# A change to a kernel

A Trainium2 kernel in raw Bass. Each change is traced through the code before it is run; then its result is given, and at the end why.

## The inputs

From the reference program:

~~~python
D_MODEL = 1024
BATCH = 1
SEQ = 1024
DEPTH = 1
CHUNK = 64
D_MIX = D_MODEL
D_MLSTM = D_MIX // 2
D_POOL = D_MIX - D_MLSTM
N_MLSTM_HEADS = 4
HEAD_DIM = D_MLSTM // N_MLSTM_HEADS
POOL_WINDOWS = (2, 4, 8, 16)
N_POOL_GROUPS = len(POOL_WINDOWS)
POOL_GROUP_DIM = D_POOL // N_POOL_GROUPS
CONV_WIDTH = 4
D_FF = 4 * D_MODEL
OFF_Q = 0
OFF_K = OFF_Q + D_MLSTM
OFF_V = OFF_K + D_MLSTM
OFF_G = OFF_V + D_MLSTM
OFF_O = OFF_G + 2 * N_MLSTM_HEADS
OFF_P = OFF_O + D_MLSTM
D_IN = OFF_P + D_POOL
ALPHA = (2.0 * DEPTH) ** 0.25
BETA = (8.0 * DEPTH) ** -0.25
LN_EPS = 1e-5
_first_inputs = first_inputs
_narrow_inputs = first_inputs
N_META = 16
Q_BLOCK = 128
D_CONV = 512
CONV_WIDTH_2 = 31
N_HEADS = 8
QK_NOPE = 64
QK_ROPE = 32
V_HEAD = 64
D_ATTN = N_HEADS * V_HEAD
Q_LORA = 384
KV_LORA = 256
ROPE_THETA = 10000.0
D_MIX_2 = D_CONV + D_ATTN
D_IN_2 = 2 * D_CONV + Q_LORA + KV_LORA + QK_ROPE
D_FF_2 = 2816
FFN_CONV_WIDTH = 3
EPS = 1e-6
NEG = -1e30
D_MIX_3 = 2 * D_MODEL
def setup_inputs(seed=0):
    out = dict(first_inputs(seed))
    for name, value in second_inputs(seed + 1).items():
        if name != "x":
            out[name + "_2"] = value
    for name, value in third_inputs(seed + 2).items():
        if name != "x":
            out[name + "_3"] = value
    return out
def setup_inputs(seed=0):
    import zlib
    import numpy as np
    out = dict(_drawn_inputs(seed))
    spreads = {}
    factors = {}
    for name, (base, spread) in spreads.items():
        noise = np.random.default_rng([zlib.crc32(name.encode()), seed]).standard_normal(out[name].shape)
        drawn = base * np.exp(spread * noise) if base else spread * noise
        out[name] = __import__('jax').numpy.asarray(drawn.astype(out[name].dtype))
    for name, factor in factors.items():
        out[name] = (out[name] * factor).astype(out[name].dtype)
    return out
~~~

## The kernel

This version passes the check below. Parts that the changes do not touch are left out, as marked.

~~~python
from contextlib import ExitStack
import numpy as np
import concourse.bass as bass
from concourse import mybir
P = 128
S = 1024
D = 1024
DC = D // P
META = 16
WIDE = 1044
PITCH = 1152
F32, F32R = mybir.dt.float32, mybir.dt.float32r
ACT, ALU, AX = mybir.ActivationFunctionType, mybir.AluOpType, mybir.AxisListType
ALPHA = 2.0 ** 0.25
LN_EPS, EPS = 1e-5, 1e-6
# ... lines 16 to 49 left out
        self.key, self.first, self.width, self.cols = key, first, width, cols
        self.slot, self.freed, self.done, self.tiles = slot, (slot, freed), None, 0
class Lane:
# ... lines 53 to 58 left out
    def settle(self):
        if self.tail is not None:
            self.wait_ge(*self.tail)
# ... lines 62 to 70 left out
    def tt(self, out, a, b, op, inc=None):
        self.mark(self.e.tensor_tensor(out, a, b, op), inc)
    def ts(self, out, a, s1, s2, op0, op1, inc=None):
# ... lines 74 to 77 left out
    def stt(self, out, a, s, b, op0, op1, inc=None):
        self.mark(self.e.scalar_tensor_tensor(out, a, s, b, op0, op1), inc)
    def scan(self, out, a, b, first, op0, op1, inc=None):
        self.mark(self.e.tensor_tensor_scan(out, a, b, first, op0, op1), inc)
    def reduce(self, out, a, op, inc=None, negate=False):
        self.mark(self.e.tensor_reduce(out, a, AX.X, op, negate=negate), inc)
    def reciprocal(self, out, a, inc=None):
        self.mark(self.e.reciprocal(out, a), inc)
    def dcopy(self, out, a, inc=None):
        self.mark(self.e.tensor_copy(out, a), inc)
    def memset(self, out, value, inc=None):
        self.mark(self.e.memset(out, value), inc)
    def act(self, out, a, func, bias=0.0, scale=1.0, accum=None, inc=None):
        if accum is None:
            self.mark(self.e.activation(out, a, func, bias=bias, scale=scale), inc)
        else:
            self.mark(self.e.activation(out, a, func, bias=bias, scale=scale, accum_out=accum), inc)
    def copy(self, out, a, inc=None):
        self.mark(self.e.copy(out, a), inc)
    def mm(self, products, inc, transpose=False):
# ... lines 98 to 121 left out
class Core:
    def __init__(self, nc, ctx, dram):
# ... lines 124 to 146 left out
        self.tiny = sb("tiny", [P, 4])
        self.ps = ctx.enter_context(nc.psum_tensor("psum", [P, 8, 512], F32))
# ... lines 149 to 167 left out
    def real(self, m):
        return self.res[:, m, META:META + S]
    def claim(self, key, width, cols, parts=1):
        before = []
# ... lines 172 to 184 left out
    def product(self, t, key, chunks, hi, lo, pieces, ready, parts=1, claimed=None):
        p, before = claimed or self.claim(key, len(pieces), pieces[0][1], parts)
# ... lines 187 to 190 left out
        for i, (t0, m) in enumerate(pieces):
# ... lines 192 to 216 left out
        before = []
# ... lines 218 to 235 left out
        before = [(self.slots[at], self.slot_uses[at])]
# ... lines 237 to 256 left out
    def product_by_piece(self, t, key, chunks, hi, lo, pieces, ready, parts, bank):
        block0 = len(self.blocks)
        self.blocks += chunks
        for i, (t0, m) in enumerate(pieces):
# ... lines 261 to 273 left out
    def moving_product(self, t, key, chunks, hi, lo, starts, ready):
# ... lines 275 to 279 left out
        for n, t0 in enumerate(starts):
# ... lines 281 to 299 left out
    def cast(self, a, tiles_done):
        while self.cast_next < min(tiles_done + 3, N_TILES):
            n = self.cast_next
            a.wait_ge(self.w_landed[n % 3], 16 * (n // 3 + 1))
            if n >= 3:
                a.wait_ge(*self.tile_used[n - 3])
            a.copy(self.w_hi[n % 3][:, :, :], self.w_raw[n % 3][:, :, :], inc=self.w_rounded)
            self.cast_next += 1
    def pool(self, g):
        for n in range(N_TILES):
            g.wait_ge(self.w_landed[n % 3], 16 * (n // 3 + 1))
            g.wait_ge(self.w_rounded, n + 1)
            for i in range(4):
                b = slice(BLOCKS // 4 * i, BLOCKS // 4 * (i + 1))
                g.tt(self.w_lo[n % 3][:, b, :], self.w_raw[n % 3][:, b, :], self.w_hi[n % 3][:, b, :].bitcast(F32),
                     ALU.subtract, inc=self.w_ready)
    def load(self, d, tiles_done):
        while self.load_next < min(tiles_done + 6, N_TILES):
            n = self.load_next
            if n >= 3:
                d.wait_ge(self.w_ready, 4 * (n - 2))
# ... lines 321 to 327 stand in the diff
        v.tt(scratch, out, out, ALU.mult)
        v.settle()
        v.stt(scratch, sums, n * eps, scratch, ALU.add, ALU.mult, inc=sums_taken)
        v.settle()
        v.ts(scratch, scratch, -0.5 / n, 1.5, ALU.mult, ALU.add)
        v.settle()
        v.tt(out, out, scratch, ALU.mult, inc=inc)
        v.settle()
    def ones_of(self, view, pieces, banks):
        return [(self.ps[:, b, 0:m], self.ones[:, :], view[:, t0:t0 + m], True, True) for b, (t0, m) in zip(banks, pieces)]
class HalfNorm:
    ADDED = {0: 5, 1: 5, 4: 7, 5: 5}
    def sums(self, u):
        return sum(8 - self.ADDED.get(w, 0) for w in range(u))
    def adds(self, u):
        return sum(self.ADDED.get(w, 0) for w in range(u))
    def __init__(self, core):
        self.k = core
        s = core.s
        self.total, self.summed, self.mean = s("norm_total"), s("norm_summed"), s("norm_mean")
        self.centred, self.square, self.squares_summed = s("norm_centred"), s("norm_square"), s("norm_squares_summed")
        self.guess, self.scaled = s("norm_guess"), s("norm_scaled")
        self.added = s("norm_square_added")
# ... lines 351 to 358 left out
    def act_mean(self, a, u, mean):
        a.wait_ge(self.summed, u + 1)
        a.act(mean, self.k.ps[:, 4 + u % 2, :], ACT.Copy, scale=1.0 / D, inc=self.mean)
# ... lines 362 to 367 left out
    def act_square_of(self, a, u, k, x, total, squares):
        a.wait_ge(self.centred, 8 * u + k + 1)
        a.wait_ge(self.squares_summed, self.sums(u))
# ... lines 371 to 376 left out
    def act_square(self, a, u, k, x, squares):
        n = len(squares)
        a.wait_ge(self.centred, 8 * u + k + 1)
        a.wait_ge(self.squares_summed, self.sums(u) + max(k - n + 1, 0))
# ... lines 381 to 383 left out
        v.tt(x, x, mean, ALU.subtract, inc=self.centred)
    def act_guess(self, a, u, root, eps):
        a.wait_ge(self.squares_summed, self.sums(u + 1))
        self.k.root_guess(a, root, self.k.ps[:, 6 + u % 2, :], D, eps, self.guess)
    def dve_root(self, v, u, root, tmp, eps):
        v.wait_ge(self.guess, u + 1)
        self.k.root_newton(v, root, tmp, self.k.ps[:, 6 + u % 2, :], D, eps)
    def dve_scale(self, v, u, k, x, gain, root):
        v.stt(x, x, self.k.column(gain, k), root, ALU.mult, ALU.mult, inc=self.scaled)
# ... lines 393 to 395 left out
        v.ts(x, x, self.k.column(shift, k), None, ALU.add, None, inc=self.scaled)
class Mixer1:
# ... lines 398 to 452 left out
    def pe_first(self, t):
        k, products = self.k, []
        for key, cols in ((("gates",), [(0, OFF_G, 4), (32, OFF_G + 4, 4)]), (("q", 0), 0)):
# ... lines 456 to 461 left out
        for c in range(8):
            t.wait_ge(self.x_ready, c + 1)
            for p, tile in products:
                t.wait_ge(k.w_ready, 4 * tile + c // 2 + 1)
                w = k.w_hi[tile % 3][:, c, :], k.w_lo[tile % 3][:, c, :]
                for i, (t0, m) in enumerate(TWO):
# ... lines 468 to 489 left out
    def pe_attend(self, t, h, fill):
        k, ps = self.k, self.k.ps
        advance(fill, self.FILL[0])
        for r, row in enumerate((self.row_m, self.row_am)):
# ... lines 494 to 519 left out
        for i, (half, j, t0, w) in enumerate(self.BLOCKS_OF):
# ... lines 521 to 546 left out
        k, ps = self.k, self.k.ps
# ... lines 548 to 597 left out
    def act_prepare(self, a, h):
# ... lines 599 to 601 left out
        for i, dst in enumerate((self.q_t, self.k_t)):
# ... lines 603 to 608 left out
    def act_attend(self, a, h):
        k, ps = self.k, self.k.ps
# ... lines 611 to 614 left out
        for g in range(2):
            a.wait_ge(self.mixed, h)
            a.wait_ge(self.spread, 4 * h + 2 + g + 1)
            a.act(self.floor[:, g * 512:(g + 1) * 512], ps[:, 4 + g, :], ACT.Exp, scale=-1.0, inc=self.spread_out)
        def exp(i):
            pr = self.prob[:, (i % 2) * 512:(i % 2) * 512 + self.BLOCKS_OF[i][3]]
            a.wait_ge(self.shifted, 12 * h + i + 1)
            a.act(pr, pr, ACT.Exp, scale=-1.0, inc=self.exped)
        exp(0)
        for i, (half, *_) in enumerate(self.BLOCKS_OF):
# ... lines 625 to 634 left out
        sums = ps[:, 6:8, :]
        a.wait_ge(self.h_sum, h + 1)
        a.act(halves_of(self.floor[:, 0:S]), sums, ACT.Copy, scale=1.0 / P, inc=self.h_mean)
# ... lines 638 to 641 left out
        k.root_guess(a, halves_of(self.m_bc[:, 0:S]), sums, P, LN_EPS, self.h_guess)
        self.act_products(a, ("root", h))
    def act(self, a):
        k = self.k
        self.act_at = [0]
        k.cast(a, -2)
        for c in range(8):
            a.wait_ge(self.x_landed[c], 16)
            a.copy(k.x_hi[:, c, 0:S], k.res[:, c, 0:S], inc=self.x_rounded)
            if c == 0:
                k.cast(a, -1)
        k.cast(a, 0)
        e_row = self.work[0:4, 1, 0:S]
        self.act_products(a, "gates")
        a.wait_ge(self.size_f, 1)
        a.act(e_row, e_row, ACT.Exp, scale=-1.0)
        a.settle()
        a.wait_ge(k.ones_set, 1)
        a.act(e_row, e_row, ACT.Ln, bias=k.tiny[0:4, 2:3], inc=self.softplus)
        self.act_products(a, ("head", 0))
        self.act_prepare(a, 0)
        for h in range(H1):
            self.act_attend(a, h)
            self.act_products(a, ("head", h + 1))
            if h + 1 < H1:
                self.act_prepare(a, h + 1)
        a.wait_ge(*k.products["pool", self.POOLS[-1]].done)
        for i, c in enumerate(self.ORDER):
            if c < 4:
                a.wait_ge(self.mixed, c + 1)
                a.copy(k.x_hi[:, c, 0:S], self.mix[:, c, 0:S], inc=self.m_rounded)
            else:
                g, n = c - 4, self.POOLS.index(c - 4)
                a.wait_ge(self.pool_mm, n + 1)
                a.act(halves_of(k.x_hi[:, c, 0:S]), k.ps[:, 4 + 2 * (n % 2):6 + 2 * (n % 2), :], ACT.Copy,
                      scale=k.column("pool_scale", g), inc=self.m_rounded)
# ... lines 678 to 727 left out
    def dve_attend(self, v, h):
        k, ps = self.k, self.k.ps
# ... lines 730 to 739 left out
        for i, (half, j, t0, w) in enumerate(self.BLOCKS_OF):
# ... lines 741 to 770 left out
        k.root_newton(v, halves_of(self.m_bc[:, 0:S]), halves_of(self.prob[:, 0:S]), ps[:, 6:8, :], P, LN_EPS)
# ... lines 772 to 776 left out
    def dve(self, v):
        k, ps, work = self.k, self.k.ps, self.work
        self.dve_at = [0]
        v.memset(k.tiny[:, 0:1], LN_EPS)
        v.memset(k.tiny[:, 1:2], EPS)
        v.memset(k.tiny[:, 2:3], 1.0)
# ... lines 783 to 807 left out
        v.tt(B, i_row, A, ALU.subtract, inc=self.rows)
        v.settle()
        v.scan(M, one_row, B, 0.0, ALU.mult, ALU.max, inc=self.rows)
        v.settle()
        v.tt(AM, A, M, ALU.add, inc=self.rows)
# ... lines 813 to 821 left out
        for i, c in enumerate(self.ORDER):
# ... lines 823 to 831 left out
class Ffn1:
# ... lines 833 to 835 left out
    def __init__(self, core, mixer, norm):
        self.k, self.mixer, self.norm, s = core, mixer, norm, core.s
# ... lines 838 to 847 left out
        halves = lambda part, slot: [plain[:, part, slot, 512 * i:512 * i + 512] for i in range(2)]
        self.mean, self.root, self.root_tmp, *self.squares = halves(1, 4) + halves(1, 5) + halves(0, 4)
        self.root2b = self.total[:, 0:512]
        self.mean2, self.root2, *self.part2 = [self.tmp[:, i, 512 * j:512 * j + 512] for i in range(2) for j in range(2)]
        *self.squares2, self.root_tmp2 = [core.x_plain[:, 1, c, META + 512:META + S] for c in range(4)]
# ... lines 853 to 856 left out
        self.event = {e: i for i, e in enumerate(self.events)}
# ... lines 858 to 861 left out
        self.x2_squares = [self.part2[0], self.part2[1]] + [self.total2[:, META + 512 * i:META + 512 * i + 512] for i in range(2)]
    def sp(self, d):
# ... lines 864 to 866 left out
        for i in range(4):
            d.dma(k.res[:, 2 * i:2 * i + 2, META:META + S], dram["x"][2 * i:2 * i + 2].rearrange("k p t -> p k t"), self.x_again[i])
        k.load(d, k.at["norm 2"][0])
        d.wait_ge(*k.products["ff1", FF1 - 1, None].done)
        d.dma(k.res[:, :, 0:META], dram["meta"], self.meta)
        for i in range(2):
# ... lines 873 to 875 left out
            c0, c1 = (0, META + 512) if i == 0 else (META + 512, WIDE)
# ... lines 877 to 879 left out
    def pe_out_first(self, t):
# ... lines 881 to 889 left out
        for n, c in enumerate(self.ORDER):
# ... lines 891 to 934 left out
    def pe_project_four(self, t):
        k, ks, products = self.k, self.rows_of(7), []
        order = [(m, c) for m in range(2) for c in range(5)] + [(0, 5), (1, 5)] + [(m, c) for m in range(2, 4) for c in range(6)]
        block0, before = len(k.blocks), k.uses(0, 1)
# ... lines 939 to 942 left out
        for n, (m, c) in enumerate(order):
# ... lines 944 to 971 left out
    def pe(self, t):
# ... lines 973 to 991 left out
        halves = k.uses(0, 1, 2, 3)
        first_use = {0: halves[0:2], 1: halves[2:4]}
# ... lines 994 to 1010 left out
        t.mm([(k.ps[:, 7, 0:META], k.ones[:, :], self.part2[0][:, META * c:META * c + META], c == 0, c == 7) for c in range(8)],
# ... lines 1012 to 1059 left out
    def act_norm(self, a, u, squares, mean, root, name, eps, apply):
        i, cols = u % 2, slice(512 * (u % 2), 512 * (u % 2) + 512)
# ... lines 1062 to 1072 left out
        self.norm.act_guess(a, u, root, eps)
# ... lines 1074 to 1077 left out
    def act(self, a):
        k = self.k
        self.act_at = [len(k.finished[:k.at["mixed"][1]])]
        def apply_1(c, cols, x):
            a.act(x, x, ACT.Identity, bias=k.column("ln1_b", c))
# ... lines 1083 to 1086 left out
        for i in range(2):
            self.act_norm(a, i, self.squares, self.mean, self.root, "1", LN_EPS, apply_1)
# ... lines 1089 to 1095 left out
        for c in range(8):
            a.act(k.x_hi[:, c, 0:META], k.res[:, c, 0:META], ACT.Copy, scale=k.column("mix_norm_g_2", c), inc=self.edge_rounded)
        a.act(self.part2[0][:, 0:8 * META].rearrange("p (k t) -> p k t", k=8), k.res[:, :, 0:META], ACT.Square, inc=self.edge_square)
        self.act_products(a, "project 7")
        a.wait_ge(self.edge_summed, 1)
        a.copy(self.total2[:, 0:META], k.ps[:, 7, 0:META])
        def apply_2(half, c):
# ... lines 1103 to 1105 left out
            if half == 0:
                a.act(x, x, ACT.Identity, bias=k.column("ln2_b", c))
                a.settle()
            a.act(k.x_hi[:, c, META + cols.start:META + cols.stop], x, ACT.Copy, scale=k.column("mix_norm_g_2", c), inc=self.x2_rounded)
# ... lines 1110 to 1117 left out
        self.norm.act_guess(a, 2, self.root2, LN_EPS)
# ... lines 1119 to 1125 left out
        self.norm.act_guess(a, 3, self.root2b, LN_EPS)
# ... lines 1127 to 1168 left out
    def dve_norm(self, v, u, mean, root, tmp, name, gain, eps, split):
        i, cols = u % 2, slice(512 * (u % 2), 512 * (u % 2) + 512)
# ... lines 1171 to 1181 left out
        self.norm.dve_root(v, u, root, tmp, eps)
# ... lines 1183 to 1188 left out
    def dve(self, v):
# ... lines 1190 to 1195 left out
        for i in range(2):
            self.dve_norm(v, i, self.mean, self.root, self.root_tmp, "1", "ln1_g", LN_EPS, split_1)
# ... lines 1198 to 1203 left out
        v.memset(k.res[:, :, META + S:WIDE], 0.0)
        for x in (k.x_hi, k.x_lo):
            v.memset(x[:, :, META + S:WIDE].bitcast(F32), 0.0)
        for c in range(8):
            v.wait_ge(self.edge_rounded, c + 1)
            v.stt(k.x_lo[:, c, 0:META], k.res[:, c, 0:META], k.column("mix_norm_g_2", c), k.x_hi[:, c, 0:META].bitcast(F32),
# ... lines 1210 to 1217 left out
        def split_2(half, c):
            real = slice(META + 512 * half, META + 512 * half + 512)
# ... lines 1220 to 1229 left out
        self.norm.dve_root(v, 2, self.root2, self.root_tmp2, LN_EPS)
# ... lines 1231 to 1241 left out
        self.norm.dve_root(v, 3, self.root2b, self.root_tmp2, LN_EPS)
# ... lines 1243 to 1251 left out
CHUNKS2 = [(h, p, b) for h in range(H2) for p, (_, _, tiles) in enumerate(PIECES2) for b in range(tiles[-1] + 1)]
A_HEAD = len(CHUNKS2) // H2
class Mixer2:
# ... lines 1255 to 1260 left out
    def __init__(self, core, ffn):
# ... lines 1262 to 1273 left out
        self.rms, self.comp_total, self.sig = T[8], T[9], T[10]
# ... lines 1275 to 1286 left out
        self.rope_landed, self.rms_sum, self.rms_guess = s("rope_landed"), s("rms_sum"), s("rms_guess")
# ... lines 1288 to 1300 left out
    def sp(self, d):
        k, dram = self.k, self.k.dram
        d.wait_ge(self.ffn.h0_spilled, 32)
        d.wait_ge(self.rms_guess, 1)
# ... lines 1305 to 1316 left out
    def pe_branch(self, t):
# ... lines 1318 to 1320 left out
        for n, summed in enumerate((1, 8, 13)):
# ... lines 1322 to 1330 left out
    def act_sums(self, a, n, out, scale):
        for r, (t0, m) in zip(self.u_ring[n], THREE):
            a.wait_ge(self.filled, r + 1)
            a.act(out[:, t0:t0 + m], self.k.ps[:, 3 + r % 3, 0:m], ACT.Copy, scale=scale, inc=self.copied)
    def act_branch(self, a):
# ... lines 1336 to 1340 left out
        for c, (ready, freed) in enumerate(((2, 0), (3, 0), (5, 4), (7, 6))):
# ... lines 1342 to 1344 left out
        for n in range(2):
# ... lines 1346 to 1357 left out
            for c in range(4):
                a.act(M[c], M[c], ACT.Silu, scale=k.column("conv_ln_g_2", c), bias=k.column("conv_ln_b_2", c), inc=self.u_step_a)
# ... lines 1360 to 1423 left out
        p, before = k.claim(key, 3, 348)
# ... lines 1425 to 1428 left out
    def pe_idle(self, t, n):
        for _ in range(n):
            t.e.matmul(self.k.ps[:, 6, 0:P], self.k.ones[:, :], self.k.ident[:, :], start=True, stop=True, skip_group_check=True)
# ... lines 1432 to 1476 left out
    def pe_values(self, t):
        k = self.k
        yield from k.moving_product(t, "v2", [("w_ukv_2", c * P, P, [(0, 2 * j * P + 64, 64), (64, (2 * j + 1) * P + 64, 64)])
                                              for c in range(2) for j in range(4)],
                                    [k.x_hi[:, 3 + c, :] for c in range(2)], [k.x_lo[:, 3 + c, :] for c in range(2)],
                                    [0] + [META + n * P for n in range(8)], lambda c: (self.p_ready, c + 1))
# ... lines 1483 to 1503 left out
    def first_key(self, i):
        return META + (i - 1) * P if i else 0
    def first_col(self, i):
        return META if i in (4, 8) else 0
    def scores(self, i):
        b, nk = (0 if i > 4 else 2), META + i * P - self.first_col(i)
# ... lines 1510 to 1512 left out
    def pe_score(self, t, h, i):
# ... lines 1514 to 1525 left out
        nk = META + i * P - k0
        edges = sorted({0, nk} | {e for e in (512,) if e < nk})
        products = [(out[:, c:e], q[0:QK, q0:q0 + P], keys[0:QK, k0 + c:k0 + e], True, True) for c, e in zip(edges, edges[1:])]
        if i == 1:
            small = self.small_scores()
            products += [(small[:, 16 * x:16 * x + 16], q[0:QK, self.first_key(j):self.first_key(j) + P], keys[0:QK, 0:META], True, True)
                         for x, j in enumerate(self.SMALL)]
        t.mm(products, self.scored)
    def pe_row(self, t, h, p):
# ... lines 1535 to 1538 left out
        for i in PIECES2[p][2]:
            w = P if i else META
# ... lines 1541 to 1544 left out
    def chunk(self, c):
# ... lines 1546 to 1548 left out
        return slice(0, P if b else META), q0, t0 + m - q0
# ... lines 1550 to 1579 left out
        r, bank = self.pe_ring(t, (self.inverted, u + 1))
        self.sums_ring.append(r)
        t.wait_ge(self.o_copied, u + 1)
        raw = self.o_raw[u % 2]
        t.mm([(self.k.ps[0:w, bank, x:x + 1], raw[64:65, x * P:x * P + w], self.k.ident[64:65, 64:65], True, True)
              for x, w in self.columns(u)], self.filled, transpose=True)
    def pe_spread(self, t, u):
        r, bank = self.pe_ring(t, (self.o_out, u + 1))
        self.spread_ring.append(r)
        t.wait_ge(self.inverted, u + 1)
        t.mm([(self.k.ps[0:64, bank, x * P:x * P + w], self.inverse[0:w, u % 2, x:x + 1].broadcast_to([w, 64]), self.k.ident[0:w, 0:w], True, True)
              for x, w in self.columns(u)], self.filled, transpose=True)
    def pe(self, t):
        k = self.k
        self.ring_freed, self.copies, self.items, self.u_ring = [], 0, 0, []
        self.rows, self.chunk_ring, self.sums_ring, self.spread_ring = {}, [], [], []
        branch = self.pe_branch(t)
        self.pe_first(t)
        k.label(("a", 0))
        self.pe_gate(t, 1)
        for i in (3, 4):
            self.pe_in(t, ("c", i), 1024 + i * P)
        self.pe_in(t, ("rot",), [(64, 1664, 32), (96, 1680, 16), (112, 1664, 16)])
        self.pe_ones(t, ("kv rms",), self.comp_total, self.row_total, 1, self.rms_sum)
        self.pe_idle(t, 16)
        for i in (0, 1, 2):
            self.pe_in(t, ("c", i), 1024 + i * P)
        self.pe_idle(t, 12)
        self.pe_ones(t, ("q rms",), self.comp_total, self.row_total, 3, self.rms_sum)
        for c in (2, 3):
            self.pe_gate(t, c)
        advance(branch, self.early_taps())
        k.label("latents")
        self.pe_idle(t, 12)
        drain(self.pe_values(t))
        drain(self.pe_keys(t, 0))
        drain(self.pe_queries(t, 0))
        k.label("heads")
        self.pe_idle(t, 12)
        for i in self.SCORE_AT.values():
            self.pe_score(t, 0, i)
        for p in range(3):
            self.pe_row(t, 0, p)
        self.pe_chunk(t, 0)
        self.pe_chunk(t, 1)
        for c in range(len(CHUNKS2)):
            h, s = divmod(c, A_HEAD)
            if s == 0:
                fill = self.pe_next_head(t, h + 1) if h + 1 < H2 else iter(())
# ... lines 1629 to 1649 left out
            t.wait_ge(*freed)
        for n, first in (("uo", 0), ("oo", 4)):
            for m in range(8):
                drain(k.product(t, (n, m), [block_of("w_out_2", first + c, m * P) for c in range(4)],
                                lambda c: k.hi_rows[:, first + c, :], lambda c: k.lo_rows[:, first + c, :], SPACED,
                                lambda c, i: [(self.m_ready, first + c + 1)]))
            if n == "uo":
                self.pe_ones(t, ("o rms",), self.A[3], self.o_total, 3, self.rms_sum)
        k.label("out 2")
    def act_root(self, a, key, out, nth, n):
        p = self.k.products[key]
        a.wait_ge(self.rms_sum, nth - 1)
        self.k.root_guess(a, thirds_of(out), self.k.view(p), n, EPS, self.rms_guess)
    def rms_parts(self):
        return [(lambda x: halves_of(x[:, META:META + S]), self.k.ps[:, 6:8, :]), (lambda x: x[:, 0:META], self.total[:, 0:META])]
    def act_gate(self, a, c):
        p = self.k.products["gate", c]
        self.k.cast(a, p.tiles)
        if c == 0:
            for name, out in (("gate", self.sig), ("a", self.u_pad[:, 0, CONV2 - 1:])):
                p = self.k.products[name, 0]
                a.wait_ge(*p.done)
                a.copy(thirds_of(out), self.k.view(p), inc=p)
            a.wait_ge(self.ffn.x2_summed, 16)
            for cols, sums in self.rms_parts():
                a.act(cols(self.rms), sums, ACT.Ln, bias=self.k.tiny[:, 1:2], scale=1.0 / D)
            a.settle()
            a.act(self.rms[:, 0:META + S], self.rms[:, 0:META + S], ACT.Exp, scale=-0.5, inc=self.rms_guess)
            a.wait_ge(self.gate_scaled, 1)
        else:
            a.wait_ge(*p.freed)
        a.act(self.sig, self.sig, ACT.Sigmoid, inc=self.gate_sig)
        self.k.cast(a, self.k.products["a", c].tiles)
    def act_squares(self, a, rows):
        k = self.k
        for n, i in enumerate(rows):
            p = k.products["c", i]
            k.cast(a, p.tiles)
            a.wait_ge(*p.freed)
            a.wait_ge(*k.products["a", 1].freed)
            if n > 1:
                a.wait_ge(self.row_total, 2)
            a.act(self.sig if n else self.comp_total, self.T[i], ACT.Square, inc=self.row_square)
    def act_products(self, a, name):
        k = self.k
        for p in k.since(self.act_at, name):
            kind, n, i = p.key if len(p.key) == 3 else (*p.key, None)
            k.cast(a, p.tiles)
            a.wait_ge(*p.done)
            cols = None if i is None else slice(THREE[i][0], THREE[i][0] + THREE[i][1])
            bank = k.ps[:, p.first, :]
            if kind == "v2":
                rows = slice(0, P if n else META)
                a.wait_ge(self.p_ready, 2)
                a.copy(self.v_t[rows, n, :, 0:64], bank[rows, :].rearrange("p (h c) -> p h c", h=H2), inc=p)
            elif kind == "keys":
# ... lines 1706 to 1708 left out
                for x in range(2):
                    rows = bank[64 * x:64 * x + 64, 0:p.cols]
                    a.act(self.keys[(2 * n + x) % 3][0:64, cols], rows, ACT.Copy, scale=QK ** -0.5)
                    a.act(self.keys_r[x][0:64, cols], rows, ACT.Copy, scale=QK ** -0.5, inc=p if x else None)
# ... lines 1713 to 1719 left out
    def act_round(self, a, h):
# ... lines 1721 to 1723 left out
        a.copy(self.q_r[0:QK, 0:META + S], self.q_t[h % 2][0:QK, 0:META + S], inc=self.q_rounded)
# ... lines 1725 to 1728 left out
    def act_exp(self, a, c):
# ... lines 1730 to 1733 left out
        if self.diagonal(c) is None:
            a.act(probs[rows, 0:m], scores[rows, 0:m], ACT.Exp, inc=self.copied)
        else:
            a.act(probs[0:64, 0:64], scores[0:64, 0:64], ACT.Exp)
            a.act(probs[:, 64:m], scores[:, 64:m], ACT.Exp, inc=self.copied)
# ... lines 1739 to 1744 left out
    def act_o_row(self, a, c):
# ... lines 1746 to 1752 left out
        a.act(spaced_of(k.hi_rows[:, 4 + c, :], 348), thirds_of(self.M[4 + c]), ACT.Copy, scale=k.column("attn_out_g_2", c),
              inc=self.m_rounded)
    def act(self, a):
# ... lines 1756 to 1761 left out
        self.act_root(a, ("kv rms",), self.T[11], 2, 2 * P)
        self.act_squares(a, (0, 1, 2))
        a.wait_ge(self.part, 2)
        self.act_root(a, ("q rms",), self.T[11], 3, 3 * P)
# ... lines 1766 to 1769 left out
        for n, i in enumerate((3, 4, 0, 1, 2)):
# ... lines 1771 to 1801 left out
        self.act_root(a, ("o rms",), self.A[0], 4, 4 * P)
# ... lines 1803 to 1811 left out
    def act_out_row(self, a, m):
        k = self.k
        a.wait_ge(*k.products["uo" if m < 4 else "oo", 7].done)
        a.act(spaced_of(k.hi_rows[:, m, :], 342), thirds_of(k.res[:, m, META - 2:META + S]), ACT.Copy, scale=k.column("ffn_norm_g_2", m),
              inc=self.n_rounded)
    def dve_root(self, v, key, out, scratch, nth, n):
        p = self.k.products[key]
        v.wait_ge(self.rms_guess, nth)
        v.settle()
        self.k.root_newton(v, thirds_of(out), thirds_of(scratch), self.k.view(p), n, EPS, sums_taken=p)
    def dve_gate(self, v, c, branch):
        k = self.k
        p = k.products["gate", c]
        if c == 0:
            all_of = slice(0, META + S)
            root, scratch = self.rms[:, all_of], self.M[2][:, all_of]
            v.wait_ge(self.rms_guess, 1)
            v.memset(self.rms[:, META + S:WIDE], 1.0)
# ... lines 1830 to 1832 left out
            for cols, sums in self.rms_parts():
                v.stt(cols(self.M[2]), sums, D * EPS, cols(self.M[2]), ALU.add, ALU.mult)
            v.settle()
            v.ts(scratch, scratch, -0.5 / D, 1.5, ALU.mult, ALU.add)
# ... lines 1837 to 1840 left out
            v.tt(self.sig, self.sig, self.rms, ALU.mult, inc=self.gate_scaled)
        else:
            v.wait_ge(*p.done)
            v.settle()
            v.tt(thirds_of(self.sig), k.view(p), thirds_of(self.rms), ALU.mult, inc=p)
        advance(branch, self.TAPS["gate"][c][0])
        v.wait_ge(self.gate_sig, c + 1)
        v.tt(self.sig, self.sig, self.rms, ALU.mult)
# ... lines 1849 to 1857 left out
    def dve_row(self, v, i, n):
# ... lines 1859 to 1863 left out
        v.tt(thirds_of(self.T[i]), k.view(p), thirds_of(self.rms), ALU.mult, inc=p)
# ... lines 1865 to 1868 left out
    def dve_normed(self, v, key, rows, nth, name):
        self.dve_root(v, key, self.T[11], self.sig, nth, len(rows) * P)
        for n, i in enumerate(rows):
            v.stt(self.T[i], self.T[i], self.k.column(name, n), self.T[11], ALU.mult, ALU.mult, inc=self.part)
    def dve_rotate_keys(self, v):
# ... lines 1874 to 1883 left out
        v.stt(out[64:96, :], out[64:96, :], QK ** -0.5, self.rms[64:96, :], ALU.mult, ALU.mult)
# ... lines 1885 to 1898 left out
    def dve_heads(self, v):
# ... lines 1900 to 1910 left out
        v.memset(self.mix[:, 4:8, META + S:WIDE], 0.0)
    def dve_max(self, v, n):
# ... lines 1913 to 1918 left out
        seen = META + i * P - self.first_col(i) - 64
# ... lines 1920 to 1954 left out
    def dve_out_row(self, v, m):
# ... lines 1956 to 1958 left out
        v.stt(lo, thirds_of(k.res[:, m, META - 2:META + S]), k.column("ffn_norm_g_2", m), hi.bitcast(F32), ALU.mult, ALU.subtract,
              inc=self.n_ready)
    def dve(self, v):
# ... lines 1962 to 1967 left out
        for n, i in enumerate((3, 4)):
# ... lines 1969 to 1972 left out
        self.dve_normed(v, ("kv rms",), (3, 4), 2, "kv_norm_g_2")
        advance(branch, self.TAPS["kv"])
        for n, i in enumerate((0, 1, 2)):
            self.dve_row(v, i, n)
            advance(branch, self.TAPS["row"][i])
        self.dve_normed(v, ("q rms",), (0, 1, 2), 3, "q_norm_g_2")
# ... lines 1979 to 1982 left out
        for n, i in enumerate((3, 4, 0, 1, 2)):
# ... lines 1984 to 2014 left out
        self.dve_root(v, ("o rms",), self.A[0], self.A[1], 4, 4 * P)
# ... lines 2016 to 2030 left out
class Ffn2:
    RING = 5
    DOWN = [(3, 1), (6, 3), (0, 0)]
    def __init__(self, core, mixer):
        self.k, self.mixer, s = core, mixer, core.s
        with ExitStack() as ctx:
# ... lines 2037 to 2040 left out
            self.rms = core.sbuf("ffn_rms", [P, WIDE], ctx=ctx)
            self.gains = core.sbuf("gains_3", [P, 8], ctx=ctx)
        self.sums = self.conv[:, :, :].rearrange("p a b -> p (a b)")[:, 0:WIDE]
        self.guess, self.convolved, self.silu, self.gated = s("ffn_rms_guess"), s("up_convolved"), s("up_silu"), s("up_gated")
# ... lines 2045 to 2052 left out
        self.group_of = {k: g for g, (_, ks) in enumerate(self.groups) for k in ks}
    def sp(self, d):
        self.k.load(d, self.k.at["ffn 2"][0])
    def pe(self, t):
# ... lines 2057 to 2062 left out
        for g, (js, ks) in enumerate(self.groups):
# ... lines 2064 to 2089 left out
    def pe_rows(self, t):
# ... lines 2091 to 2094 left out
        p, before = k.claim(("up", 0, 0), 3, 342)
# ... lines 2096 to 2098 left out
        for c in range(8):
# ... lines 2100 to 2102 left out
            for i, (t0, m) in enumerate(FFN2):
# ... lines 2104 to 2108 left out
    def pe_square_sum(self, t):
# ... lines 2110 to 2112 left out
        k.claim_banks(("h rms",), 6, 2, 348, 3)
        t.wait_ge(self.mixer.h_total, 7)
        t.mm(k.ones_of(self.mixer.T[8], THREE, (6, 7, 0)), self.mixer.rms_sum)
    def pe_second(self, t):
# ... lines 2117 to 2120 left out
        before = k.uses(0)
# ... lines 2122 to 2124 left out
        for i in (1, 2, 0):
            t0, m = FFN2[i]
            if i == 0:
                t.wait_ge(*k.products["h rms",].freed)
# ... lines 2129 to 2134 left out
    def pe_first_two(self, t, g, ks):
# ... lines 2136 to 2141 left out
        before = [k.uses(slot) for _, slot in places]
        for m, (first, slot) in enumerate(places):
            products.append(k.claim_banks(("down", g, m), first, 2, 512, slot))
        k.kind, k.turn = 2, 1
        for n, (m, c) in enumerate(order):
# ... lines 2147 to 2151 left out
            for i, (t0, cols) in enumerate(TWO):
# ... lines 2153 to 2155 left out
    def act(self, a):
        k = self.k
        a.wait_ge(self.mixer.rms_sum, 4)
        p, sums = k.products["h rms",], thirds_of(self.sums)
        a.copy(sums[:, 2, :], k.ps[:, 0, 0:348])
        a.copy(sums[:, 0:2, :], k.view(p), inc=p)
        a.settle()
        k.root_guess(a, thirds_of(self.rms[:, :]), thirds_of(self.sums), D, EPS, self.guess)
        for g, (js, ks) in enumerate(self.groups):
            last = g == len(self.groups) - 1
            for j in js:
                for i in range(2):
                    k.cast(a, k.products["up", j, i].tiles)
                a.wait_ge(self.convolved, j + 1)
                a.act(self.conv[:, 0, :], self.conv[:, 0, :], ACT.Silu, inc=self.silu)
                a.wait_ge(self.gated, j + 1)
                if j >= self.RING:
                    a.wait_ge(*k.products["down", self.group_of[j - self.RING], 7].done)
                a.copy(self.h_hi[:, j % self.RING, :], self.conv[:, 0, :], inc=self.h_rounded)
            for m in range(8):
                k.cast(a, k.products["down", g, m].tiles)
                if last:
                    x = k.real(m)
                    a.wait_ge(self.h_ready, FF2)
                    a.wait_ge(*k.products["down", g, m].freed)
                    a.wait_ge(self.total, 2 * (m - 1))
                    a.act(self.up[:, 0, 0:S] if m else self.conv[:, 0, :], x, ACT.Square, inc=self.square)
                    a.act(self.up[:, 1, 0:S] if m else self.conv[:, 1, :], x, ACT.Square, scale=k.column("final_norm_g_2", m), inc=self.square)
                    a.wait_ge(*k.products["up", FF2 - 1, 1].done)
                    a.act(k.x_hi[:, m, 0:S], x, ACT.Copy, scale=self.gains[:, m:m + 1], inc=self.x3_rounded)
    def dve(self, v):
        k = self.k
        scratch = self.up[:, :, :].rearrange("p a b -> p (a b)")[:, 0:WIDE]
        v.wait_ge(self.guess, 1)
        v.tt(self.gains[:, :], k.vec[:, VCOL["final_norm_g_2"]:VCOL["final_norm_g_2"] + 8],
             k.vec[:, VCOL["pre_norm_g_3"]:VCOL["pre_norm_g_3"] + 8], ALU.mult)
        k.root_newton(v, thirds_of(self.rms[:, :]), thirds_of(scratch), thirds_of(self.sums), D, EPS)
        for g, (js, ks) in enumerate(self.groups):
            last = g == len(self.groups) - 1
            for j in js:
                for i in range(2):
# ... lines 2197 to 2201 left out
                    v.tt(thirds_of(up), k.view(p), thirds_of(self.rms[:, META - 2:META + S]), ALU.mult, inc=p)
# ... lines 2203 to 2232 left out
class Mixer3:
    FILL_TOTAL, FILL_V, FILL_NORM, FILL_SGU, FILL_FIRST, FILL_STEP, FILL_SUM, FILL_ROOT, FILL_TURN, FILL_KEYS = 6, 4, 2, 6, 3, 2, 4, 6, 32, 8
    SCALE, TAU = P ** -0.5, 1.0 / 16.0
    def __init__(self, core, ffn, norm):
        self.k, self.ffn, self.norm, ffn.next = core, ffn, norm, self
# ... lines 2238 to 2249 left out
        self.rms, self.tmp, self.rms2 = W[0], W[1], W[2]
        self.w_s, self.b_s = T[6].rearrange("p (g t) -> p g t", g=8), T[7]
        self.total, self.mean, self.root, self.lr, self.sp_t = W[3], W[4], T[0], T[5], T[3]
# ... lines 2253 to 2256 left out
        self.guess, self.scale_ready, self.x_scaled, self.spilled = s("x3_root_guess"), s("x3_scale"), s("x3_scaled"), s("x3_spilled")
# ... lines 2258 to 2272 left out
    def sp(self, d):
# ... lines 2274 to 2278 left out
        d.dma(dram["spill_3"][:, :, 0:S], k.res[:, :, META:META + S], self.spilled)
# ... lines 2280 to 2290 left out
    def pe_two_values(self, t):
# ... lines 2292 to 2297 left out
        for c in range(8):
            for p, before, tile in products:
# ... lines 2300 to 2305 left out
                for i, (t0, m) in enumerate(TWO):
# ... lines 2307 to 2327 left out
        ps = self.k.ps
# ... lines 2329 to 2333 left out
        k, ps = self.k, self.k.ps
# ... lines 2335 to 2378 left out
    def pe_update(self, t, h, c):
        ps, n, rows = self.k.ps, c // 2, slice(64 * (c % 2), 64 * (c % 2) + 64)
# ... lines 2381 to 2384 left out
        t.mm([(ps[:, 7, i * P:(i + 1) * P], self.kd_tok[rows, n * P:(n + 1) * P], v[rows, n * P:(n + 1) * P], True, True)
              for i, v in enumerate(self.v)], self.kv)
    def pe_scores(self, t, h, n):
        cols = slice(n * P, (n + 1) * P)
# ... lines 2389 to 2395 left out
    def pe_gla(self, t, first):
        k, ps = self.k, self.k.ps
        drain(first)
        k.label(("next", 0))
        for h in range(H3):
# ... lines 2401 to 2425 left out
            for n in range(8):
# ... lines 2427 to 2431 left out
                for i, v in enumerate(self.v):
# ... lines 2433 to 2487 left out
            a.copy(dst[:, half * 512:(half + 1) * 512], self.k.ps[:, 6 + half, :], inc=self.turned_out)
    def act_vt(self, a, g):
        for half in range(2):
            a.wait_ge(self.vt_turned, 2 * g + half + 1)
            a.wait_ge(self.spatial, g - 1)
            a.copy(self.vt[g % 2][:, half * 512:(half + 1) * 512], self.k.ps[:, 6 + half, :], inc=self.vt_ready)
    def act_sgu(self, a):
        k, ps = self.k, self.k.ps
        self.act_products(a, "v3")
        for u in (4, 5):
            self.norm.act_mean(a, u, self.mean[:, 512 * (u - 4):512 * (u - 3)])
            if u == 4:
                self.act_products(a, "v3 sum")
            self.act_products(a, ("v3 mean", u))
            for g in range(8):
                self.norm.act_square_of(a, u, g, self.M[g][:, 512 * (u - 4):512 * (u - 3)], self.T[u - 1][:, 512:1024],
                                        [self.T[3][:, 0:512], self.T[4][:, 0:512]])
                if u == 4:
                    self.act_products(a, ("v3 square", u, g))
                else:
                    k.cast(a, k.at["v3 square", u, g][0])
        halves = [slice(0, 512), slice(512, 1024)]
        for i, cols in enumerate(halves):
            a.wait_ge(self.norm.squares_summed, self.norm.sums(5 + i))
            a.act(self.root[:, cols], ps[:, 6 + i, :], ACT.Ln, bias=k.tiny[:, 1:2], scale=1.0 / D)
        a.settle()
        for cols in halves:
            a.act(self.root[:, cols], self.root[:, cols], ACT.Exp, scale=-0.5, inc=self.norm.guess)
        self.act_products(a, "v3 gate")
        for g in range(8):
            for i, cols in enumerate(halves):
                a.wait_ge(self.norm.scaled, 32 + 2 * g + i + 1)
                a.act(self.M[g][:, cols], self.M[g][:, cols], ACT.Identity, bias=k.column("a_ln_b_3", g), inc=self.v_normed)
            if g == 1:
                self.act_vt(a, 0)
        for g in range(8):
            if g:
                self.act_vt(a, g)
            else:
                self.act_products(a, "v3 normed")
            self.act_products(a, ("sgu", g))
            self.act_products(a, ("sgu end", g))
    def act_gla(self, a):
        k, ps = self.k, self.k.ps
        self.act_products(a, ("next", 0))
        for h in range(H3):
            a.wait_ge(self.b_out, 2 * h)
            self.act_turned(a, self.v[0], 3 * h)
            a.wait_ge(self.size, h + 1)
            a.act(self.e_t, self.e_t, ACT.Exp, scale=-1.0)
            a.settle()
            a.act(self.e_t, self.e_t, ACT.Ln, bias=k.tiny[:, 2:3], inc=self.soft)
            a.wait_ge(self.b_ready, h + 1)
            a.act(self.ends[:, :], self.chunks(self.b_t)[:, :, CHUNK - 1:CHUNK].rearrange("p c l -> p (c l)"), ACT.Exp, scale=self.TAU)
            a.wait_ge(self.less, h + 1)
            a.act(self.e_t, self.kd, ACT.Exp, scale=self.TAU, inc=self.grown)
            a.act(self.ke, self.kd, ACT.Exp, scale=-self.TAU, inc=self.grown)
            a.act(self.qb, self.b_t, ACT.Exp, scale=self.TAU, inc=self.grown)
            a.wait_ge(self.less_end, h + 1)
            a.act(self.kd, self.kd, ACT.Exp, scale=self.TAU, inc=self.grown)
# ... lines 2548 to 2591 left out
        k, cols = self.k, slice(0, S) if half is None else slice(512 * half, 512 * half + 512)
# ... lines 2593 to 2604 left out
    def act(self, a):
        k, ps = self.k, self.k.ps
        self.act_at, self.activated = [k.at["ffn 2"][1]], {}
        k.cast(a, k.at["ffn 2"][0])
        a.wait_ge(self.ffn.moments, 2)
        k.root_guess(a, halves_of(self.rms), ps[:, 4:6, :], D, EPS, self.guess)
        a.wait_ge(self.scale_ready, 1)
        k.root_guess(a, self.rms2, self.tmp, D, EPS, self.guess)
        self.act_sgu(a)
        self.act_gla(a)
# ... lines 2615 to 2644 left out
    def dve_normed(self, v, c):
        x = self.k.real(c)
        v.stt(x, x, self.k.column("final_norm_g_2", c), self.rms, ALU.mult, ALU.mult, inc=self.x_scaled)
# ... lines 2648 to 2654 left out
    def dve_sgu(self, v):
        k, ps = self.k, self.k.ps
# ... lines 2657 to 2684 left out
        for g in range(8):
            r = g % 2
            self.dve_products(v, ("sgu", g))
            bias = self.b_s[:, g * P:(g + 1) * P].unsqueeze(1).broadcast_to([P, 8, P])
            v.settle()
            v.wait_ge(self.spatial, g + 1)
            v.tt(self.sp_t.rearrange("p (n t) -> p n t", n=8), ps[:, 4:6, :].rearrange("p a (n t) -> p (a n) t", t=P), bias, ALU.add,
# ... lines 2692 to 2700 left out
        ps = self.k.ps
# ... lines 2702 to 2717 left out
        k, ps = self.k, self.k.ps
# ... lines 2719 to 2796 left out
        k, cols = self.k, slice(0, S) if half is None else slice(512 * half, 512 * half + 512)
# ... lines 2798 to 2803 left out
        root, scratch, cols = self.lr[:, 512:1024], self.lr[:, 0:512], slice(512 * i, 512 * i + 512)
# ... lines 2805 to 2826 left out
    def dve(self, v):
        k, ps = self.k, self.k.ps
        self.dve_at = [k.at["ffn 2"][1]]
        v.wait_ge(self.guess, 1)
        v.settle()
        k.root_newton(v, halves_of(self.rms), halves_of(self.tmp), ps[:, 4:6, :], D, EPS)
        v.tt(self.tmp, self.rms, self.rms, ALU.mult)
# ... lines 2834 to 2837 left out
        v.wait_ge(self.guess, 2)
        v.settle()
        k.root_newton(v, self.rms2, self.W[3], self.tmp, D, EPS)
        v.tt(self.rms2, self.rms2, self.rms, ALU.mult)
        self.dve_sgu(v)
        self.dve_gla(v)
class Out3:
    A_ROWS = [2, 3, 4, 0, 1, 5, 6, 7]
    ROWS = [0, 1, 2, 3, 4, 5, 10, 11, 12, 6, 7, 8, 9, 13, 14, 15]
    def __init__(self, core, mixer, out):
# ... lines 2848 to 2860 left out
        self.guess, self.finished = s("y_guess"), s("y_finished")
        self.x3_back = [s(f"x_landed{4 + i}") for i in range(4)]
        self.stored = [s(f"stored{i}") for i in range(4)]
    def sp(self, d):
# ... lines 2865 to 2868 left out
        for n, c in enumerate(self.A_ROWS):
# ... lines 2870 to 2980 left out
    def act(self, a):
        k = self.k
        self.act_at = [k.at["last sum"][1]]
        k.cast(a, k.at["mix 3"][0])
        self.act_products(a, "half 3")
        a.wait_ge(self.summed, 1)
        k.root_guess(a, self.root(0)[0], k.ps[:, 6, :], D, EPS, self.guess)
        self.act_products(a, "rest 3")
        for c in range(8):
            self.act_products(a, ("post", c))
        self.act_products(a, "end")
        a.wait_ge(self.summed, 2)
        k.root_guess(a, self.root(1)[0], k.ps[:, 7, :], D, EPS, self.guess)
# ... lines 2994 to 3001 left out
    def dve_post(self, v, i):
        k = self.k
        root, scratch = self.root(i)
        v.wait_ge(self.guess, i + 1)
        v.settle()
        k.root_newton(v, root, scratch, k.ps[:, 6 + i, :], D, EPS)
# ... lines 3008 to 3027 left out
        norm = HalfNorm(core)
# ... lines 3029 to 3062 left out
def weight_array(blocks, inputs):
    w = np.zeros((N_TILES, P, BLOCKS, P), np.float32)
    for i, (name, row, rows, cols) in enumerate(blocks):
# ... lines 3066 to 3082 left out
def kernel(**inputs):
# ... lines 3084 to 3090 left out
    arrays = {
# ... lines 3092 to 3095 left out
        "meta": inputs["meta_tokens_2"].T.reshape(DC, P, META).transpose(1, 0, 2),
# ... lines 3097 to 3111 left out
    return np.ascontiguousarray(r.results[0]["out_dram"].reshape(D, S).T)[None]
~~~

## The check

Each version is built for the chip and then run in the instruction-level simulator with its race detector on. The run must end, and the outputs must be finite and agree with the reference within bounds. A version can fail by a data race, a semaphore race, a deadlock, NaN or inf, wrong values, a read of memory that it has not written, or a refusal by the build. The simulator fills memory that was never written with NaN and refuses most reads of bytes that still belong to an earlier tile.

## Change 1, to the kernel above

~~~diff
--- before.py
+++ after.py
@@ -321,7 +321,7 @@
             d.dma(self.w_raw[n % 3][:, :, :], self.dram["w"][n], self.w_landed[n % 3])
             self.load_next += 1
     def root_guess(self, a, out, sums, n, eps, inc):
-        a.act(out, sums, ACT.Ln, bias=self.tiny[:, 0:1] if eps == LN_EPS else self.tiny[:, 1:2], scale=1.0 / n)
+        a.act(out, sums, ACT.Abs_reciprocal_sqrt, bias=self.tiny[:, 0:1] if eps == LN_EPS else self.tiny[:, 1:2], scale=1.0 / n)
         a.settle()
         a.act(out, out, ACT.Exp, scale=-0.5, inc=inc)
     def root_newton(self, v, out, scratch, sums, n, eps, inc=None, sums_taken=None):
~~~

### Trace

1. The diff has one hunk with one changed line, in `root_guess`. The first activation's function goes from `ACT.Ln` to `ACT.Abs_reciprocal_sqrt`. The operands `out`, `sums`, the bias column of `tiny`, and `scale=1.0 / n` are unchanged. No buffer, bank, semaphore, shape or index changes. Every caller is touched, among them Mixer1 heads, `HalfNorm.act_guess` (Ffn1), Mixer2 `act_root`, Ffn2, Mixer3 and Out3.

2. Ordering and sync. The sequence is still activation, `a.settle()`, then a second activation with `inc=inc`. The number of increments is the same, so waits such as `v.wait_ge(self.guess, u + 1)` and `v.wait_ge(self.rms_guess, nth)` see the same counts. The accesses to `sums` and to `out` are the same ones in the same order. The edit gives no new race, deadlock or unwritten read.

3. Is the operand form legal? The bias is still a [P, 1] column, written by `v.memset(k.tiny[:, 0:1], LN_EPS)` and `v.memset(k.tiny[:, 1:2], EPS)`, and the scale is an immediate. Per the Trainium skill (ScalarE: Activation LUTs), an ACTIVATE computes func(scale * in + bias), whatever the function. That page warns about the accuracy of `Rsqrt` and `Reciprocal`; it does not name this function. Whether a builder refuses this enum member cannot be read from the printed lines, so no finding rests on that. Different table sets would cost time only here, since the build places the loads.

4. What does the pair of activations compute now? Let x = sums / n + eps. Before: the first step gives ln(x), and the second line, `a.act(out, out, ACT.Exp, scale=-0.5, inc=inc)`, gives exp(-0.5 ln x) = x^-0.5. That is the reciprocal root. Now the first step already gives x^-0.5, but the Exp line is an unchanged context line and still runs. The result is g = exp(-0.5 * x^-0.5), which is not the reciprocal root except near one x.

5. Numbers for the guess. At x = 1: g = exp(-0.5) = 0.607, where 1 is right. At x = 2: x^-0.5 = 0.707 and g = exp(-0.354) = 0.702, which is right by coincidence. At x = 4: g = exp(-0.25) = 0.779, where 0.5 is right. At x = 0.01: g = exp(-5) = 0.0067, where 10 is right.

6. Does Newton repair it? `root_newton` squares the guess, multiplies by (sums + n * eps), applies `v.ts(scratch, scratch, -0.5 / n, 1.5, ALU.mult, ALU.add)` and multiplies into `out`. That is g * (1.5 - 0.5 * x * g²), applied once, with no loop. At x = 1: 0.607 * (1.5 - 0.184) = 0.799, 20 per cent low. At x = 4: 0.779 * (1.5 - 1.213) = 0.22, where 0.5 is right. At x = 0.01: about 0.010, where 10 is right. At x = 10: g = 0.854 and the result is about -1.83, the wrong sign, where 0.316 is right. One step does not close an error of this size.

7. Could a later normalisation hide it? A wrong root varies with the column's x, so it is not one global factor. Several norms share the fault, among them Mixer1's head norms with n = P, both norms in Ffn1, the latent and output RMS norms of Mixer2, the FFN RMS, roots in Mixer3, and finally Out3. Out3's `k.root_guess(a, self.root(0)[0], k.ps[:, 6, :], D, EPS, self.guess)` followed by `k.root_newton(v, root, scratch, k.ps[:, 6 + i, :], D, EPS)` belongs to the last norm in the printed flow, and the lines applying it are left out. All of these columns would have to lie near x = 2 to survive; the printed lines give no such constraint.

8. Does NaN or inf come first? The sums in these norms are of squares, so x is at least eps, up to rounding. At x = 1e-5 the reciprocal root is about 316 and exp(-158) underflows to 0; Newton then gives 0, which is finite. Large x gives g near 1 and a finite negative result near 1.5 - 0.5x. Growth across stages could in principle compound, and Mixer3's gates use exponentials; but nothing printed forces an overflow, and ordinary x of order 1 to 10 keeps the values moderate.

9. Weighing: the synchronisation and memory use are unaltered, and the arithmetic fault occurs on every schedule, starting with Mixer1's head norm. Overflow is only possible, and a refusal of the function is not supported by the code. The forecast is a run that ends with finite but wrong outputs.

Verdict before the run: it gives wrong values (chance of passing: 3 in 100).

### Result

The version produced NaN or inf.

~~~text
NonfiniteError: up_conv_2 has 65774 nonfinite elements, 50.18157958984375%
~~~

## Trying a fix

Step 4 found the fault: `ACT.Exp` still follows the new function. By step 6 the root is negative at large x, about 1.5 - 0.5x; chained norms then cube scale, likely giving the 65774 nonfinite elements (50.18157958984375%) of `up_conv_2`. The new function must be the sole step and carry `inc`.

~~~diff
--- before.py
+++ after.py
@@ -322,7 +322,5 @@
             self.load_next += 1
     def root_guess(self, a, out, sums, n, eps, inc):
-        a.act(out, sums, ACT.Abs_reciprocal_sqrt, bias=self.tiny[:, 0:1] if eps == LN_EPS else self.tiny[:, 1:2], scale=1.0 / n)
-        a.settle()
-        a.act(out, out, ACT.Exp, scale=-0.5, inc=inc)
+        a.act(out, sums, ACT.Abs_reciprocal_sqrt, bias=self.tiny[:, 0:1] if eps == LN_EPS else self.tiny[:, 1:2], scale=1.0 / n, inc=inc)
     def root_newton(self, v, out, scratch, sums, n, eps, inc=None, sums_taken=None):
         v.tt(scratch, out, out, ALU.mult)
~~~

The single activation writes the reciprocal root itself, and the Newton step then refines a near-right guess. Each call still gives `inc` one increment, now after the only read of `sums` and the only write of `out`, so every count holds. The risk is a left-out line that leaned on the dropped `a.settle()` or on the semaphore `mark` chose for the first activation. The simulator has already run the function, so a pass is likely. Chance of passing: 89 in 100.

The patched version passed the check.

The run confirms that the single activation cures the fault and that the left-out lines lean on nothing removed; the patched version was not run on a chip. It gives up nothing of the change. One correction: step 6 gives the negative root at x = 10, but "about 1.5 - 0.5x" comes from step 8. The link from that growth to `up_conv_2` stays an inference, since the lines between are left out. `act_gate` and `act_sgu` keep complete, correct `Ln` and `Exp` pairs.

## Why change 1 failed

The rule comes from the code's arithmetic: exp(-0.5·ln x) is x^-0.5 only as a pair, and before the change the `Ln` kept the Exp line right. For large x the faulty root turns mean square x into about 0.25x³. By the Trainium skill (ScalarE: Activation LUTs), ACTIVATE computes func(scale * in + bias), so a chip would evaluate the same wrong formula; where it would overflow was not run.

The trace in hindsight. Steps 4 to 6 hold. Step 8 went wrong: "nothing printed forces an overflow, and ordinary x of order 1 to 10 keeps the values moderate". It named growth across stages but did not compute it, and assumed that the next norm begins at ordinary x.

Step 6 had already given a root of -1.83 at x = 10. That makes the mean square near 34 for the next norm, whose root is about -11.6. With gains, residuals and layers between the norms ignored, the mean square then runs about 4·10³, 2·10¹⁰, 2·10³⁰, and the next scaling passes fp32's 3.4·10³⁸. This is an illustration: `act_gate` keeps its complete pair, so that norm does not join the chain. The growth made NaN or inf the likelier result, but certainty needs input magnitudes and gains that are not printed.

The message does not show the first overflow, nor why about half the elements are nonfinite. Step 9 repeated the slip by ranking overflow as only possible.

To carry over. When a change replaces one half of a two-step formula, check that the two steps together still compute the intended value; here the other half had to go. If a normaliser becomes wrong, feed its output into the next norm for several stages before choosing between wrong values and overflow.
